# A change to a kernel

A Trainium2 kernel in raw Bass. Each change is traced through the code before it is run; then its result is given, and at the end why.

## The inputs

From the reference program:

~~~python
D_MODEL = 1024
BATCH = 1
SEQ = 256
DEPTH = 2
DEC_BATCH = 8
DEC_SEQ = 4
PAST_LEN = 2048
PAGE_SIZE = 128
N_MIXERS = 2
N_A_LAYERS = (DEPTH + 1) // 2
N_B_LAYERS = DEPTH // 2
CHUNK = 128
D_A = 2 * D_MODEL
N_GROUPS_A = 8
D_GROUP_A = D_A // N_GROUPS_A
D_B = D_MODEL
CONV_W = 3
PEER_HEADS = 8
N_KEYS = 128
N_EXPERTS = N_KEYS * N_KEYS
D_QUERY = 256
D_HALF = D_QUERY // 2
TOPK_HALF = 16
TOPK = 16
PEER_BLOCK = 256
EPS = 1e-6
kernel_name = "hybrid_gmlp_shortconv_peer_step"
_drawn_inputs = setup_inputs
def setup_inputs(seed: int = 0) -> dict:
    key = jax.random.key(seed)
    ks = jax.random.split(key, 20)
    f32 = jnp.float32
    nrm = lambda k, shape, scale: jax.random.normal(k, shape, f32) * scale
    return {
        "x_prompt": nrm(ks[0], (BATCH, SEQ, D_MODEL), 1.0),
        "x_sample": nrm(ks[1], (DEC_BATCH, DEC_SEQ, D_MODEL), 1.0),
        "state_conv": nrm(ks[2], (N_B_LAYERS, DEC_BATCH, CONV_W - 1, D_B), 0.5),
        "norm_mix": 1.0 + nrm(ks[3], (DEPTH, D_MODEL), 0.02),
        "norm_ffn": 1.0 + nrm(ks[4], (DEPTH, D_MODEL), 0.02),
        "norm_final": 1.0 + nrm(ks[5], (D_MODEL,), 0.02),
        "a_w_in": nrm(ks[6], (N_A_LAYERS, D_MODEL, 2 * D_A), D_MODEL ** -0.5),
        "a_ln_g": 1.0 + nrm(ks[7], (N_A_LAYERS, D_A), 0.02),
        "a_ln_b": nrm(ks[8], (N_A_LAYERS, D_A), 0.02),
        "a_w_s": nrm(ks[9], (N_A_LAYERS, N_GROUPS_A, CHUNK, CHUNK), CHUNK ** -0.5),
        "a_b_s": 1.0 + nrm(ks[10], (N_A_LAYERS, N_GROUPS_A, CHUNK), 0.02),
        "a_w_out": nrm(ks[11], (N_A_LAYERS, D_A, D_MODEL), D_A ** -0.5),
        "b_w_in": nrm(ks[12], (N_B_LAYERS, D_MODEL, 3 * D_B), D_MODEL ** -0.5),
        "b_conv_w": nrm(ks[13], (N_B_LAYERS, CONV_W, D_B), CONV_W ** -0.5),
        "b_w_out": nrm(ks[14], (N_B_LAYERS, D_B, D_MODEL), D_B ** -0.5),
        "peer_w_query": nrm(ks[15], (DEPTH, D_MODEL, PEER_HEADS * D_QUERY), D_MODEL ** -0.5),
        "peer_sub_keys": nrm(ks[16], (DEPTH, PEER_HEADS, 2, N_KEYS, D_HALF), D_HALF ** -0.5),
        "peer_expert_u": nrm(ks[17], (DEPTH, N_EXPERTS, D_MODEL), D_MODEL ** -0.5),
        "peer_expert_v": nrm(ks[18], (DEPTH, N_EXPERTS, D_MODEL), 0.5 * PEER_HEADS ** -0.5),
    }
def setup_inputs(seed=0):
    import zlib
    import numpy as np
    out = dict(_drawn_inputs(seed))
    spreads = {}
    factors = {'norm_ffn': 3.031, 'norm_final': 7.282, 'a_ln_g': 2.82, 'a_ln_b': 4.316}
    for name, (base, spread) in spreads.items():
        noise = np.random.default_rng([zlib.crc32(name.encode()), seed]).standard_normal(out[name].shape)
        drawn = base * np.exp(spread * noise) if base else spread * noise
        out[name] = __import__('jax').numpy.asarray(drawn.astype(out[name].dtype))
    for name, factor in factors.items():
        out[name] = (out[name] * factor).astype(out[name].dtype)
    return out
~~~

## The kernel

This version passes the check below. Parts that the changes do not touch are left out, as marked.

~~~python
from contextlib import ExitStack
import numpy as np
import concourse.bass as bass
from concourse import mybir
F32 = mybir.dt.float32
U32 = mybir.dt.uint32
ALU = mybir.AluOpType
ACT = mybir.ActivationFunctionType
AX_X = mybir.AxisListType.X
P = 128
D = 1024
KD = D // P
DA = 2 * D
KA = DA // P
LAYERS = 2
NT = 3
ROWS = [128, 128, 32]
COL = [0, 128, 256]
LCOL = [0, 0, 128]
TOK = 288
PASSES = [(0, (0,)), (0, (1, 2)), (1, (0,)), (1, (1, 2))]
WIDTH = [128, 160, 128, 160]
MAXW = max(WIDTH)
SB, SS = 8, 4
HEADS, NKEYS, TOPK = 8, 128, 16
HP = 2 * HEADS
EXPERTS = NKEYS * NKEYS
GROUPS = 8
EPS = 1e-6
WCOLS = 512
HALF = 8
URING, VRING = 8, 4
FOLD = P // 32
HEADS_OF = [HEADS, HEADS, HEADS // FOLD]
HEAD0 = [0, HEADS_OF[0], HEADS_OF[0] + HEADS_OF[1]]
LAYER_HEADS = sum(HEADS_OF)
NEG = -3.0e38
LAYER_CHUNKS = [
# ... lines 39 to 45 left out
CHUNKS = LAYER_CHUNKS[0] + LAYER_CHUNKS[1]
LAYER_CHUNK0 = [0, len(LAYER_CHUNKS[0])]
PASS_CHUNK0 = [sum(len(LAYER_CHUNKS[l]) for l, _ in PASSES[:n]) for n in range(len(PASSES))]
ROOTS = ([("mix", 0, t) for t in range(NT)] + [("ln", 0, 0), ("ffn", 0, 0), ("ln", 0, 1), ("ln", 0, 2),
         ("ffn", 0, 1), ("ffn", 0, 2), ("mix", 1, 0), ("ffn", 1, 0), ("mix", 1, 1), ("mix", 1, 2),
         ("ffn", 1, 1), ("ffn", 1, 2)] + [("final", 1, t) for t in range(NT)])
NORMS = [("mix", 0, 0), ("mix", 0, 1), ("mix", 0, 2), ("ffn", 0, 0), ("ffn", 0, 1), ("ffn", 0, 2),
# ... lines 53 to 81 left out
def trunk(nc, x_tok, w_chunks, gains, ln_gain, ln_bias, w_s, b_s, conv_w, conv_state, sub_keys,
          expert_u, expert_v, ident_c, iota_c, fold_c, tril_c, smask_c,
          y_tok, v_rows, conv_prompt, conv_sample):
    G = plan_groups()
    with ExitStack() as ctx:
        def sb(name, shape, dt=F32):
            return ctx.enter_context(nc.sbuf_tensor(name, shape, dt))
        def sem(name):
            return ctx.enter_context(nc.semaphore(name))
        x = [sb(f"x{t}", [P, D]) for t in range(NT)]
        xn = [sb(f"xn{t}", [P, D]) for t in range(NT)]
# ... lines 93 to 95 left out
        uring = sb("uring", [P, URING, D])
        vring = sb("vring", [P, VRING, D])
# ... lines 98 to 107 left out
        iota = sb("iota", [P, TOPK])
# ... lines 109 to 121 left out
        idx = sb("idx", [P, NT, HEADS * TOPK], U32)
        gate = sb("gate", [P, NT, HEADS * TOPK])
# ... lines 124 to 126 left out
        a_raw = sb("a_raw", [P, TOPK])
        a_gelu = sb("a_gelu", [P, TOPK])
        wgt = sb("wgt", [P, TOPK])
        sh = sb("sh", [P, 2, NKEYS])
        tv = sb("tv", [P, 2, TOPK])
        ti = sb("ti", [P, 2, TOPK], U32)
        tif = sb("tif", [P, 2, TOPK])
        cand = sb("cand", [P, TOPK, TOPK])
        cv = sb("cv", [P, TOPK])
        ci = sb("ci", [P, TOPK], U32)
        cpos = sb("cpos", [P, 2, TOPK], U32)
        cposf = sb("cposf", [P, 2, TOPK])
        pick = sb("pick", [P, 2, TOPK, TOPK])
        picked = sb("picked", [P, 2, TOPK])
        eidx = sb("eidx", [P, TOPK])
# ... lines 142 to 157 left out
        psum = ctx.enter_context(nc.psum_tensor("psum", [P, 8 * 512], F32))
        def bank(key, n=512, rows=P, at=0):
            b = G[key][1]
            return psum[0:rows, b * 512 + at:b * 512 + at + n]
# ... lines 162 to 168 left out
        scores_copied = sem("scores_copied")
# ... lines 170 to 173 left out
        routed = sem("routed")
        xn2_spread, idx2_ready = sem("xn2_spread"), sem("idx2_ready")
        staged = sem("staged")
        granted, granted_act, granted_dve = sem("granted"), sem("granted_act"), sem("granted_dve")
        u_landed = [sem(f"u_landed{r}") for r in range(URING)]
        v_landed = [sem(f"v_landed{r}") for r in range(VRING)]
        u_used, v_used = sem("u_used"), sem("v_used")
        exp_done, gelu_done, w_ready = sem("exp_done"), sem("gelu_done"), sem("w_ready")
        y_ready, conv_ready = sem("y_ready"), sem("conv_ready")
        v_rows_out, conv_out, y_out = sem("v_rows_out"), sem("conv_out"), sem("y_out")
        N_CONST = 8
        block = ctx.enter_context(nc.Block())
        def route_index(l, t):
            return (l * NT + t) * HEADS
        def head_index(l, t):
            return l * LAYER_HEADS + HEAD0[t]
        def wait_group(e, key):
            e.wait_ge(group_done, G[key][0] + 1)
        @block.sync
        def _(sp):
# ... lines 194 to 200 left out
            for n, (l, _) in enumerate(PASSES):
# ... lines 202 to 207 left out
                with sp.Fori(1 if n == 0 else 0, len(LAYER_CHUNKS[l]) // 2) as i:
                    for r in range(2):
                        sp.wait_ge(w_used, used + 2 * i + r - 1)
                        sp.dma_start(wring[:, r, :, :], w_chunks[first + 2 * i + r]).then_inc(w_landed[r], 16)
            sp.wait_ge(group_done, G[("s", 1, 2, 3)][0] + 1)
            sp.dma_start(gain[:, 0, :], gains[4:5, :].partition_broadcast(P)).then_inc(gain_landed, 16)
            for t in range(NT):
                sp.wait_ge(y_ready, t + 1)
                sp.dma_start(y_tok[COL[t]:COL[t] + ROWS[t], :], xn[t][0:ROWS[t], :]).then_inc(y_out, 16)
            sp.wait_ge(y_out, 16 * NT)
        @block.gpsimd
        def _(pool):
# ... lines 220 to 258 left out
            for l in range(LAYERS):
                for t in range(NT):
                    if t == 2:
                        pool.wait_ge(idx2_ready, l + 1)
                    H = HEADS_OF[t]
# ... lines 264 to 275 left out
            def open_group(key):
                before = G[key][4]
                if before is None:
                    return
                _, _, who, rank, _ = G[before]
                if who == "scores":
                    pe.wait_ge(scores_copied, route_index(before[1], before[2]) + 2 * before[3] + 2)
                else:
                    pe.wait_ge(vector_read if who == "vector" else scalar_read, rank)
            def scalar_has_read(key):
                pe.wait_ge(scalar_read, G[key][3])
# ... lines 287 to 299 left out
            def chunk(n):
                pe.wait_ge(w_landed[n % 2], 16 * (n // 2 + 1))
                return wring[:, n % 2, :, :]
            def chunk_used(key):
                wait_group(pe, key)
                pe.sem_inc(w_used, 1)
            def blocks(n, c0, columns, name, count):
                for c in range(count // 4):
                    w = chunk(c0 + c)
                    for j in range(4):
                        key = (name, n, 4 * c + j)
                        open_group(key)
                        for k in range(KD):
                            last = nc.tensor.matmul(bank(key, WIDTH[n]), w[:, k, j * P:(j + 1) * P],
                                                    xT[:, k, columns], start=(k == 0), stop=(k == KD - 1))
                        last.then_inc(group_done, 1)
                    chunk_used(key)
                return c0 + count // 4
# ... lines 318 to 339 left out
            def fold_sums(l):
                pe.wait_ge(v_used, TOPK * (l + 1) * LAYER_HEADS)
                for c in range(2):
                    key = ("fold", l, c)
                    open_group(key)
                    nc.tensor.matmul(bank(key, WCOLS, 32), fold[:, :], acc2[:, c * WCOLS:(c + 1) * WCOLS],
                                     start=True, stop=True).then_inc(group_done, 1)
# ... lines 347 to 352 left out
                transposes(l, "mix", tiles)
# ... lines 354 to 388 left out
                transposes(l, "ffn", tiles)
# ... lines 390 to 404 left out
        def _(act):
# ... lines 406 to 414 left out
            for b in range(SB):
                act.dma_start(ws2[SS * b:SS * b + SS, :, :], w_s[0:SS, :, 0:SS]).then_inc(ws2_landed, 16)
            act.dma_start(keys[:, :, :], sub_keys[0]).then_inc(keys_landed, 16)
            def read(key, out, func, n=512, rows=P):
                wait_group(act, key)
                nc.scalar.activation(out, bank(key, n, rows), func).then_inc(scalar_read, 1)
            def read_transposes(l, which, tiles):
                for t in tiles:
                    for j in range(2):
                        key = ("xT", l, which, t, j)
                        wait_group(act, key)
                        src = bank(key).rearrange("p (a b) -> p a b", b=P)[:, :, 0:ROWS[t]]
                        nc.scalar.copy(xT[:, 4 * j:4 * j + 4, COL[t]:COL[t] + ROWS[t]], src
                                       ).then_inc(scalar_read, 1)
            def roots(which, l, tiles):
                for t in tiles:
                    act.wait_ge(root_asked, ROOTS.index((which, l, t)) + 1)
                    nc.scalar.activation(root[0:ROWS[t], t:t + 1], root[0:ROWS[t], t:t + 1], ACT.Sqrt
                                         ).then_inc(root_taken, 1)
            def read_v(tiles):
                for c in range(4):
                    for t in tiles:
                        read(("v", c, t), v[t][0:ROWS[t], c * WCOLS:(c + 1) * WCOLS], ACT.Gelu_apprx_tanh,
                             rows=ROWS[t])
            def read_blocks(n, name, out, func, b0, b1):
                for b in range(b0, b1):
                    read((name, n, b), out[:, b, 0:WIDTH[n]], func, n=WIDTH[n])
            def spread_xn2():
                for f in range(1, FOLD):
                    nc.scalar.copy(xn[2][32 * f:32 * f + 32, :], xn[2][0:32, :]).then_inc(xn2_spread, 1)
            def weigh(l, t, i):
                g = head_index(l, t) + i
                scores = gate2[:, bass.ds(i * TOPK, TOPK)] if t == 2 else gate[:, t, bass.ds(i * TOPK, TOPK)]
                if not (isinstance(g, int) and g == 0):
                    act.wait_ge(w_ready, g)
                    act.sem_inc(granted_act, 1)
                act.wait_ge(u_used, TOPK * (g + 1))
                act.sem_inc(granted_act, 1)
                nc.scalar.activation(eexp[:, :], scores, ACT.Exp, accum_out=esum[:, :]).then_inc(exp_done, 1)
                nc.scalar.activation(a_gelu[:, :], a_raw[:, :], ACT.Gelu_apprx_tanh).then_inc(gelu_done, 1)
            roots("mix", 0, (0,))
# ... lines 456 to 463 left out
            read_blocks(0, "q", qT, ACT.Copy, 0, HP)
            act.dma_start(lng, ln_gain.partition_broadcast(P)).then_inc(ln_landed, 16)
            act.dma_start(lnb, ln_bias.partition_broadcast(P)).then_inc(ln_landed, 16)
            read_transposes(0, "mix", (1, 2))
            read_v((1, 2))
# ... lines 469 to 471 left out
            weigh(0, 0, 1)
            act.wait_ge(v_normed, NT)
            act.dma_start(v_rows, v[2][0:32, :]).then_inc(v_rows_out, 16)
            read_blocks(1, "mix", mT, ACT.Copy, 0, KA)
            weigh(0, 0, 2)
# ... lines 477 to 485 left out
            weigh(0, 1, 0)
            act.wait_ge(v_rows_out, 16)
            read_transposes(1, "mix", (0,))
            read_blocks(2, "bch", bchT, ACT.Copy, 0, 3 * KD)
# ... lines 490 to 527 left out
        def _(dve):
            steps = [0]
            def did(instruction):
                steps[0] += 1
                instruction.then_inc(step, 1)
                return steps[0]
            def after(n):
                dve.wait_ge(step, n)
            def ask_roots(tiles):
                after(steps[0])
                for t in tiles:
                    r = ROWS[t]
                    nc.vector.tensor_scalar(root[0:r, t:t + 1], msq[0:r, t:t + 1], EPS, None, ALU.add
                                            ).then_inc(root_asked, 1)
            def rstd_of(which, l, tiles):
                for t in tiles:
                    r = ROWS[t]
                    dve.wait_ge(root_taken, ROOTS.index((which, l, t)) + 1)
                    did(nc.vector.reciprocal(rstd[0:r, t:t + 1], root[0:r, t:t + 1]))
                after(steps[0])
            def norm_stats(tiles):
                for t in tiles:
                    r = ROWS[t]
                    did(nc.vector.scalar_tensor_tensor(
                        out=xn[t][0:r, :], in0=x[t][0:r, :], scalar=1.0 / D, in1=x[t][0:r, :],
                        op0=ALU.mult, op1=ALU.mult, accum_out=msq[0:r, t:t + 1]))
                ask_roots(tiles)
            def norm_apply(which, l, tiles):
                rstd_of(which, l, tiles)
                for t in tiles:
                    r = ROWS[t]
                    nc.vector.scalar_tensor_tensor(
                        out=xn[t][0:r, :], in0=x[t][0:r, :], scalar=rstd[0:r, t:t + 1],
                        in1=gain[0:r, 1 if which == "ffn" else 0, :], op0=ALU.mult, op1=ALU.mult
                    ).then_inc(y_ready if which == "final" else xn_ready, 1)
            def add_groups(name, l, tiles):
                for c in range(2):
                    for t in tiles:
                        key = (name, l, c) if name == "fold" else (name, l, c, t)
                        wait_group(dve, key)
                        r, s = ROWS[t], slice(c * WCOLS, (c + 1) * WCOLS)
                        nc.vector.tensor_tensor(x[t][0:r, s], x[t][0:r, s], bank(key, WCOLS, r), ALU.add
                                                ).then_inc(vector_read, 1)
                dve.wait_ge(vector_read, G[key][3])
            def ln_stats(tiles):
                for t in tiles:
                    r = ROWS[t]
                    dve.wait_ge(scalar_read, G[("v", 3, t)][3])
                    for c in range(4):
                        did(nc.vector.bn_stats(stats[0:r, t, c, :], v[t][0:r, c * WCOLS:(c + 1) * WCOLS]))
                    after(steps[0])
                    after(did(nc.vector.bn_aggr(mv[0:r, t, :], stats[0:r, t, :, :].rearrange("p a b -> p (a b)"))))
                    did(nc.vector.tensor_copy(msq[0:r, t:t + 1], mv[0:r, t, 1:2]))
                ask_roots(tiles)
            def ln_apply(tiles):
                rstd_of("ln", 0, tiles)
                dve.wait_ge(ln_landed, 32 if tiles == (0,) else 64)
                for t in tiles:
                    r = ROWS[t]
                    after(did(nc.vector.tensor_scalar(v[t][0:r, :], v[t][0:r, :], mv[0:r, t, 0:1],
                                                      rstd[0:r, t:t + 1], ALU.subtract, ALU.mult)))
                    after(did(nc.vector.tensor_tensor(v[t][0:r, :], v[t][0:r, :], lng[0:r, :], ALU.mult)))
                    nc.vector.tensor_tensor(v[t][0:r, :], v[t][0:r, :], lnb[0:r, :], ALU.add
                                            ).then_inc(v_normed, 1)
            def spatial_gate(n):
                dve.wait_ge(scalar_read, G[("mix", n, KA - 1)][3])
                w = WIDTH[n]
                nc.vector.tensor_tensor(uT[:, :, 0:w], uT[:, :, 0:w], mT[:, :, 0:w], ALU.mult
                                        ).then_inc(gated, 1)
            def short_conv(n, t):
                dve.wait_ge(scalar_read, G[("bch", n, 3 * KD - 1)][3])
                samples = n == 3
                if t == 0:
                    did(nc.vector.memset(zP[:, :, 0:2], 0.0))
                did(nc.vector.tensor_tensor(zP[:, :, 2 + t * P:2 + (t + 1) * P], cT[:, :, 0:P], hT[:, :, 0:P],
                                            ALU.mult))
                if samples:
                    did(nc.vector.tensor_copy(zS[:, :, :, 0:2], state[:, :, :, :]))
                    for k in range(KD):
                        c, h = (m[:, k, P:MAXW].rearrange("p (b s) -> p b s", s=SS) for m in (cT, hT))
                        did(nc.vector.tensor_tensor(zS[:, k, :, 2:6], c, h, ALU.mult))
                after(steps[0])
                for tap in range(3):
                    for k in range(KD):
                        pairs = [(gT[:, k, 0:P], zP[:, k, t * P + tap:t * P + tap + P])]
                        if samples:
                            pairs.append((gT[:, k, P:MAXW].rearrange("p (b s) -> p b s", s=SS),
                                          zS[:, k, :, tap:tap + SS]))
                        for dst, src in pairs:
                            w = convw[:, tap, k:k + 1]
                            if tap == 0:
                                did(nc.vector.tensor_scalar(dst, src, w, None, ALU.mult))
                            else:
                                did(nc.vector.scalar_tensor_tensor(out=dst, in0=src, scalar=w, in1=dst,
                                                                   op0=ALU.mult, op1=ALU.add))
                    after(steps[0])
                w = WIDTH[n]
                nc.vector.tensor_tensor(gT[:, :, 0:w], gT[:, :, 0:w], bT[:, :, 0:w], ALU.mult).then_inc(gated, 1)
                if samples:
                    nc.vector.tensor_copy(cpn[:, :, :], zP[:, :, 256:258])
                    nc.vector.tensor_copy(csn[:, :, :, :], zS[:, :, :, 4:6])
                    dve.drain().then_inc(conv_ready, 1)
            def route(l, t, i):
                R = ROWS[t]
                V = nc.vector
                def top16(values, best, where):
                    V.max(best[:, 0:8], values)
                    dve.drain()
                    V.max_index(where[:, 0:8], best[:, 0:8], values)
                    dve.drain()
                    V.match_replace(values, best[:, 0:8], values, NEG)
                    dve.drain()
                    V.max(best[:, 8:16], values)
                    dve.drain()
                    V.max_index(where[:, 8:16], best[:, 8:16], values)
                def halves():
                    b0 = G[("s", l, t, 0)][1] * 512
                    V.tensor_copy(sh[0:R, :, :].rearrange("p a b -> p (a b)"),
                                  psum[0:R, bass.ds(b0 + i * 2 * NKEYS, 2 * NKEYS)]).then_inc(scores_copied, 1)
                    dve.drain()
                    for op in range(5):
                        for p in range(2):
                            s, b, w = sh[0:R, p, :], tv[0:R, p, :], ti[0:R, p, :]
                            if op == 0:
                                V.max(b[:, 0:8], s)
                            elif op == 1:
                                V.max_index(w[:, 0:8], b[:, 0:8], s)
                            elif op == 2:
                                V.match_replace(s, b[:, 0:8], s, NEG)
                            elif op == 3:
                                V.max(b[:, 8:16], s)
                            else:
                                V.max_index(w[:, 8:16], b[:, 8:16], s)
                        dve.drain()
                def candidates():
                    V.tensor_copy(tif[0:R, :, :], ti[0:R, :, :])
                    V.tensor_tensor(cand[0:R, :, :],
                                    tv[0:R, 0, :].unsqueeze(2).to_broadcast([R, TOPK, TOPK]),
                                    tv[0:R, 1:2, :].to_broadcast([R, TOPK, TOPK]), ALU.add)
                    dve.drain()
                    top16(cand[0:R, :, :].rearrange("p a b -> p (a b)"), cv[0:R, :], ci[0:R, :])
                    dve.drain()
                def positions():
                    V.tensor_scalar(gate[0:R, t, bass.ds(i * TOPK, TOPK)], cv[0:R, :], cv[0:R, 0:1], None,
                                    ALU.subtract)
                    V.tensor_single_scalar(cpos[0:R, 0, :], ci[0:R, :], 4, ALU.logical_shift_right)
                    V.tensor_single_scalar(cpos[0:R, 1, :], ci[0:R, :], TOPK - 1, ALU.bitwise_and)
                    dve.drain()
                    V.tensor_copy(cposf[0:R, :, :], cpos[0:R, :, :])
                    dve.drain()
                def keys_of():
                    for p in range(2):
                        V.tensor_tensor(pick[0:R, p, :, :],
                                        cposf[0:R, p, :].unsqueeze(2).to_broadcast([R, TOPK, TOPK]),
                                        iota[0:R, :].unsqueeze(1).to_broadcast([R, TOPK, TOPK]), ALU.is_equal)
                    dve.drain()
                    for p in range(2):
                        V.tensor_tensor(pick[0:R, p, :, :], pick[0:R, p, :, :],
                                        tif[0:R, p:p + 1, :].to_broadcast([R, TOPK, TOPK]), ALU.mult)
                    dve.drain()
                    V.tensor_reduce(picked[0:R, :, :].rearrange("p a b -> p (a b)"),
                                    pick[0:R, :, :, :].rearrange("p a b c -> p (a b) c"), AX_X, ALU.add)
                    dve.drain()
                def finish():
                    V.scalar_tensor_tensor(out=eidx[0:R, :], in0=picked[0:R, 0, :], scalar=float(NKEYS),
                                           in1=picked[0:R, 1, :], op0=ALU.mult, op1=ALU.add)
                    dve.drain()
                    V.tensor_scalar(idx[0:R, t, bass.ds(i * TOPK, TOPK)], eidx[0:R, :], float(l * EXPERTS), None,
                                    ALU.add).then_inc(routed, 1)
                return [halves, candidates, positions, keys_of, finish]
            def gather_head(l, t, i, u, vv, beside=None):
                g = head_index(l, t) + i
                into = acc2 if t == 2 else x[t]
                for k in range(TOPK):
                    if u:
                        dve.wait_ge(u_landed[k % URING], 16 * (TOPK // URING * g + k // URING + 1))
                        nc.vector.scalar_tensor_tensor(
                            out=uring[:, k % URING, :], in0=uring[:, k % URING, :], scalar=1.0, in1=xn[t][:, :],
                            op0=ALU.mult, op1=ALU.mult, accum_out=a_raw[:, k:k + 1]).then_inc(u_used, 1)
                    if vv:
                        n = TOPK * (g - 1) + k
                        if not (isinstance(n, int) and n == 0):
                            dve.wait_ge(v_used, n)
                        dve.wait_ge(v_landed[k % VRING], 16 * (TOPK // VRING * (g - 1) + k // VRING + 1))
                        nc.vector.scalar_tensor_tensor(
                            out=into[:, :], in0=vring[:, k % VRING, :], scalar=wgt[:, k:k + 1], in1=into[:, :],
                            op0=ALU.mult, op1=ALU.add).then_inc(v_used, 1)
                    for f in (beside or {}).get(k, ()):
                        f()
                if u:
                    dve.wait_ge(exp_done, g + 1)
                    nc.vector.reciprocal(erec[:, :], esum[:, :])
                    dve.drain()
                    dve.wait_ge(gelu_done, g + 1)
                    if vv:
                        dve.wait_ge(v_used, TOPK * g)
                    nc.vector.scalar_tensor_tensor(out=wgt[:, :], in0=a_gelu[:, :], scalar=erec[:, 0:1],
                                                   in1=eexp[:, :], op0=ALU.mult, op1=ALU.mult
                                                   ).then_inc(w_ready, 1)
                    dve.wait_ge(w_ready, g + 1)
            def heads(l, t, first, stop, routes=None, extra=None):
                def beside(i):
                    at = {k: list(f) for k, f in (extra or {}).items()}
                    for m, (rl, rt, rh) in enumerate(routes(i) if routes else ()):
                        for n, f in enumerate(route(rl, rt, rh)):
                            at.setdefault(1 + 7 * m + n, []).append(f)
                    return at
                if stop - first == 1:
                    gather_head(l, t, first, True, first > 0, beside(first))
                else:
                    with dve.Fori(first, stop) as i:
                        gather_head(l, t, i, True, True, beside(i))
            def scores_ready(l, t):
                wait_group(dve, ("s", l, t, 3))
# ... lines 742 to 754 left out
            for g in range(GROUPS):
                nc.vector.copy_predicated(wsm[:, g, :], tril[:, :], zeros[:, :])
                nc.vector.copy_predicated(wsm2[:, g, :, :], smask[:, :, :],
                                          ws2[:, g:g + 1, :].to_broadcast([32, SB, SS]))
            dve.drain().then_inc(ws_ready, 1)
            ln_stats((0,))
            ln_apply((0,))
# ... lines 762 to 769 left out
            dve.drain()
            dve.wait_ge(xn_ready, NORMS.index(("ffn", 0, 0)) + 1)
            heads(0, 0, 0, 1, lambda i: [(0, 0, 1), (0, 0, 2)], {15: [lambda: ln_stats((1, 2))]})
            heads(0, 0, 1, 2, lambda i: [(0, 0, 3), (0, 0, 4)], {0: [lambda: ln_apply((1, 2))]})
            heads(0, 0, 2, 3, lambda i: [(0, 0, 5), (0, 0, 6)], {6: [lambda: spatial_gate(1)]})
            heads(0, 0, 3, 4, lambda i: [(0, 0, 7)],
# ... lines 776 to 778 left out
            heads(0, 0, 5, HEADS, lambda i: [(0, 1, 2 * i - 10), (0, 1, 2 * i - 9)])
            gather_head(0, 0, HEADS, False, True)
            dve.wait_ge(v_used, TOPK * head_index(0, 1))
            dve.wait_ge(gain_landed, 64)
            heads(0, 1, 0, 1, lambda i: [(0, 1, 6), (0, 1, 7)], {0: [lambda: norm_stats((0,))]})
            scores_ready(0, 2)
            heads(0, 1, 1, 2, lambda i: [(0, 2, 0), (0, 2, 1)], {0: [lambda: norm_apply("mix", 1, (0,))]})
            heads(0, 1, 2, 3, lambda i: [(0, 2, 2), (0, 2, 3)],
                  {0: [lambda: short_conv(2, 0)],
                   15: [lambda: add_groups("out", 1, (0,)), lambda: norm_stats((0,))]})
            heads(0, 1, 3, 4, lambda i: [(0, 2, 4), (0, 2, 5)], {0: [lambda: norm_apply("ffn", 1, (0,))]})
            heads(0, 1, 4, 5, lambda i: [(0, 2, 6), (0, 2, 7)])
            scores_ready(1, 0)
            heads(0, 1, 5, HEADS, lambda i: [(1, 0, 2 * i - 10), (1, 0, 2 * i - 9)])
            def spread_samples():
                n = HEADS_OF[2] * TOPK
                for f in range(FOLD):
                    for dst, src in ((idx2, idx), (gate2, gate)):
                        nc.vector.tensor_copy(dst[32 * f:32 * f + 32, :], src[0:32, 2, f * n:(f + 1) * n])
                dve.drain().then_inc(idx2_ready, 1)
            spread_samples()
            gather_head(0, 1, HEADS, False, True)
            dve.wait_ge(xn2_spread, FOLD - 1)
            heads(0, 2, 0, 1, lambda i: [(1, 0, 6), (1, 0, 7)])
            heads(0, 2, 1, 2)
            gather_head(0, 2, HEADS_OF[2], False, True)
            dve.wait_ge(xn_ready, NORMS.index(("ffn", 1, 0)) + 1)
            heads(1, 0, 0, 1, None,
                  {1: [lambda: add_groups("fold", 0, (2,)), lambda: norm_stats((1, 2)),
# ... lines 808 to 813 left out
            heads(1, 0, 5, HEADS, lambda i: [(1, 1, 2 * i - 10), (1, 1, 2 * i - 9)])
            gather_head(1, 0, HEADS, False, True)
            dve.wait_ge(v_used, TOPK * head_index(1, 1))
            dve.wait_ge(gain_landed, 80)
            heads(1, 1, 0, 1, lambda i: [(1, 1, 6), (1, 1, 7)], {0: [lambda: norm_stats((0,))]})
            scores_ready(1, 2)
            heads(1, 1, 1, 2, lambda i: [(1, 2, 0), (1, 2, 1)], {0: [lambda: norm_apply("final", 1, (0,))]})
            heads(1, 1, 2, 5, lambda i: [(1, 2, 2 * i - 2), (1, 2, 2 * i - 1)])
            heads(1, 1, 5, HEADS)
            spread_samples()
            gather_head(1, 1, HEADS, False, True)
            dve.wait_ge(v_used, TOPK * head_index(1, 2))
            dve.wait_ge(xn2_spread, 2 * (FOLD - 1))
            heads(1, 2, 0, 1, None, {0: [lambda: norm_stats((1,))]})
# ... lines 828 to 832 left out
_OUTS = {"y_tok": (TOK, D), "v_rows": (32, DA), "conv_prompt": (P, KD, 2), "conv_sample": (P, KD, SB, 2)}
def kernel(x_prompt, x_sample, state_conv, norm_mix, norm_ffn, norm_final,
# ... lines 835 to 842 left out
    a = {
# ... lines 844 to 858 left out
        "iota_c": np.tile(np.arange(TOPK, dtype=np.float32), (P, 1)),
# ... lines 860 to 866 left out
    for name, arr in a.items():
        arrays[name + "_dram"] = arr = np.ascontiguousarray(arr)
        aps[name] = nc.dram_tensor(name + "_dram", arr.shape, mybir.dt.from_np(arr.dtype), kind="ExternalInput").ap()
    for name, shape in _OUTS.items():
        aps[name] = nc.dram_tensor(name + "_dram", shape, F32, kind="ExternalOutput").ap()
# ... lines 872 to 879 left out
~~~

## The check

Each version is built for the chip and then run in the instruction-level simulator with its race detector on. The run must end, and the outputs must be finite and agree with the reference within bounds. A version can fail by a data race, a semaphore race, a deadlock, NaN or inf, wrong values, a read of memory that it has not written, or a refusal by the build. The simulator fills memory that was never written with NaN and refuses most reads of bytes that still belong to an earlier tile. The race detector takes semaphore waits and drains, with what follows from them, as order. Queue order serves between TensorE's matmuls and transposes, except in the row-tile case below; on another engine it does not order a compute instruction's write after an earlier compute instruction's read, whatever the distance. It also counts as data races, when nothing orders them, two engines on one PSUM bank and 32-partition quadrant, reads included; two matmuls from different row tiles of one tiling mode into one bank and quadrant; and two Pool instructions in which different Q7 cores both read or both write the same 16 partitions, the cores being counted from each operand's start partition. A wait on an engine's compute instruction covers its earlier compute instructions. Most reads of SBUF or PSUM bytes last written under another tensor's name are refused, padding included.

## Change 1, to the kernel above

~~~diff
--- before.py
+++ after.py
@@ -127,18 +127,19 @@
         a_raw = sb("a_raw", [P, TOPK])
         a_gelu = sb("a_gelu", [P, TOPK])
         wgt = sb("wgt", [P, TOPK])
-        sh = sb("sh", [P, 2, NKEYS])
-        tv = sb("tv", [P, 2, TOPK])
-        ti = sb("ti", [P, 2, TOPK], U32)
-        tif = sb("tif", [P, 2, TOPK])
-        cand = sb("cand", [P, TOPK, TOPK])
-        cv = sb("cv", [P, TOPK])
-        ci = sb("ci", [P, TOPK], U32)
-        cpos = sb("cpos", [P, 2, TOPK], U32)
-        cposf = sb("cposf", [P, 2, TOPK])
-        pick = sb("pick", [P, 2, TOPK, TOPK])
-        picked = sb("picked", [P, 2, TOPK])
-        eidx = sb("eidx", [P, TOPK])
+        pick = sb("pick", [P, 4 * TOPK, TOPK])
+        work = pick[:, :, :].rearrange("p a b -> p (a b)")
+        sh = work[:, 0:4 * NKEYS].rearrange("p (a b) -> p a b", b=NKEYS)
+        cand = work[:, 4 * NKEYS:8 * NKEYS].rearrange("p (m a b) -> p m a b", a=TOPK, b=TOPK)
+        tv = sb("tv", [P, 4, TOPK])
+        ti = sb("ti", [P, 4, TOPK], U32)
+        tif = sb("tif", [P, 4, TOPK])
+        cv = sb("cv", [P, 2, TOPK])
+        ci = sb("ci", [P, 2, TOPK], U32)
+        cpos = sb("cpos", [P, 2, 2, TOPK], U32)
+        cposf = sb("cposf", [P, 4 * TOPK])
+        picked = sb("picked", [P, 2, 2, TOPK])
+        eidx = sb("eidx", [P, 2, TOPK])
         eexp = sb("eexp", [P, TOPK])
         esum = sb("esum", [P, 1])
         erec = sb("erec", [P, 1])
@@ -178,7 +179,8 @@
         u_landed = [sem(f"u_landed{r}") for r in range(URING)]
         v_landed = [sem(f"v_landed{r}") for r in range(VRING)]
         u_used, v_used = sem("u_used"), sem("v_used")
-        exp_done, gelu_done, w_ready = sem("exp_done"), sem("gelu_done"), sem("w_ready")
+        exp_done, w_ready = sem("exp_done"), sem("w_ready")
+        gelu_half_done, gelu_done = sem("gelu_half_done"), sem("gelu_done")
         y_ready, conv_ready = sem("y_ready"), sem("conv_ready")
         v_rows_out, conv_out, y_out = sem("v_rows_out"), sem("conv_out"), sem("y_out")
         N_CONST = 8
@@ -448,10 +450,17 @@
                 if not (isinstance(g, int) and g == 0):
                     act.wait_ge(w_ready, g)
                     act.sem_inc(granted_act, 1)
-                act.wait_ge(u_used, TOPK * (g + 1))
-                act.sem_inc(granted_act, 1)
+                if t == 2:
+                    act.wait_ge(idx2_ready, l + 1)
+                else:
+                    act.wait_ge(routed, route_index(l, t) + i + 1)
+                    act.sem_inc(granted_act, 1)
                 nc.scalar.activation(eexp[:, :], scores, ACT.Exp, accum_out=esum[:, :]).then_inc(exp_done, 1)
-                nc.scalar.activation(a_gelu[:, :], a_raw[:, :], ACT.Gelu_apprx_tanh).then_inc(gelu_done, 1)
+                for h, done in enumerate((gelu_half_done, gelu_done)):
+                    act.wait_ge(u_used, TOPK * g + (h + 1) * HALF)
+                    act.sem_inc(granted_act, 1)
+                    c = slice(h * HALF, (h + 1) * HALF)
+                    nc.scalar.activation(a_gelu[:, c], a_raw[:, c], ACT.Gelu_apprx_tanh).then_inc(done, 1)
             roots("mix", 0, (0,))
             read_transposes(0, "mix", (0,))
             roots("mix", 0, (1, 2))
@@ -630,113 +639,121 @@
             def route(l, t, i):
                 R = ROWS[t]
                 V = nc.vector
-                def top16(values, best, where):
-                    V.max(best[:, 0:8], values)
-                    dve.drain()
-                    V.max_index(where[:, 0:8], best[:, 0:8], values)
-                    dve.drain()
-                    V.match_replace(values, best[:, 0:8], values, NEG)
-                    dve.drain()
-                    V.max(best[:, 8:16], values)
-                    dve.drain()
-                    V.max_index(where[:, 8:16], best[:, 8:16], values)
-                def halves():
+                sides = [(sh[0:R, m, :], tv[0:R, m, :], ti[0:R, m, :]) for m in range(4)]
+                both = [(cand[0:R, m, :, :].rearrange("p a b -> p (a b)"), cv[0:R, m, :], ci[0:R, m, :])
+                        for m in range(2)]
+                def copy_scores():
                     b0 = G[("s", l, t, 0)][1] * 512
                     V.tensor_copy(sh[0:R, :, :].rearrange("p a b -> p (a b)"),
-                                  psum[0:R, bass.ds(b0 + i * 2 * NKEYS, 2 * NKEYS)]).then_inc(scores_copied, 1)
-                    dve.drain()
-                    for op in range(5):
-                        for p in range(2):
-                            s, b, w = sh[0:R, p, :], tv[0:R, p, :], ti[0:R, p, :]
-                            if op == 0:
-                                V.max(b[:, 0:8], s)
-                            elif op == 1:
-                                V.max_index(w[:, 0:8], b[:, 0:8], s)
-                            elif op == 2:
-                                V.match_replace(s, b[:, 0:8], s, NEG)
-                            elif op == 3:
-                                V.max(b[:, 8:16], s)
-                            else:
-                                V.max_index(w[:, 8:16], b[:, 8:16], s)
-                        dve.drain()
+                                  psum[0:R, bass.ds(b0 + i * 2 * NKEYS, 4 * NKEYS)]).then_inc(scores_copied, 2)
+                    dve.drain()
+                def first8(lists):
+                    for values, best, _ in lists:
+                        V.max(best[:, 0:8], values)
+                    dve.drain()
+                    for values, best, where in lists:
+                        V.max_index(where[:, 0:8], best[:, 0:8], values)
+                    dve.drain()
+                def next8(lists):
+                    for values, best, _ in lists:
+                        V.match_replace(values, best[:, 0:8], values, NEG)
+                    dve.drain()
+                    for values, best, _ in lists:
+                        V.max(best[:, 8:16], values)
+                    dve.drain()
+                    for values, best, where in lists:
+                        V.max_index(where[:, 8:16], best[:, 8:16], values)
                 def candidates():
+                    dve.drain()
                     V.tensor_copy(tif[0:R, :, :], ti[0:R, :, :])
-                    V.tensor_tensor(cand[0:R, :, :],
-                                    tv[0:R, 0, :].unsqueeze(2).to_broadcast([R, TOPK, TOPK]),
-                                    tv[0:R, 1:2, :].to_broadcast([R, TOPK, TOPK]), ALU.add)
-                    dve.drain()
-                    top16(cand[0:R, :, :].rearrange("p a b -> p (a b)"), cv[0:R, :], ci[0:R, :])
+                    for m in range(2):
+                        V.tensor_tensor(cand[0:R, m, :, :],
+                                        tv[0:R, 2 * m, :].unsqueeze(2).to_broadcast([R, TOPK, TOPK]),
+                                        tv[0:R, 2 * m + 1:2 * m + 2, :].to_broadcast([R, TOPK, TOPK]), ALU.add)
                     dve.drain()
                 def positions():
-                    V.tensor_scalar(gate[0:R, t, bass.ds(i * TOPK, TOPK)], cv[0:R, :], cv[0:R, 0:1], None,
-                                    ALU.subtract)
-                    V.tensor_single_scalar(cpos[0:R, 0, :], ci[0:R, :], 4, ALU.logical_shift_right)
-                    V.tensor_single_scalar(cpos[0:R, 1, :], ci[0:R, :], TOPK - 1, ALU.bitwise_and)
-                    dve.drain()
-                    V.tensor_copy(cposf[0:R, :, :], cpos[0:R, :, :])
-                    dve.drain()
-                def keys_of():
-                    for p in range(2):
-                        V.tensor_tensor(pick[0:R, p, :, :],
-                                        cposf[0:R, p, :].unsqueeze(2).to_broadcast([R, TOPK, TOPK]),
-                                        iota[0:R, :].unsqueeze(1).to_broadcast([R, TOPK, TOPK]), ALU.is_equal)
-                    dve.drain()
-                    for p in range(2):
-                        V.tensor_tensor(pick[0:R, p, :, :], pick[0:R, p, :, :],
-                                        tif[0:R, p:p + 1, :].to_broadcast([R, TOPK, TOPK]), ALU.mult)
-                    dve.drain()
-                    V.tensor_reduce(picked[0:R, :, :].rearrange("p a b -> p (a b)"),
-                                    pick[0:R, :, :, :].rearrange("p a b c -> p (a b) c"), AX_X, ALU.add)
+                    dve.drain()
+                    V.tensor_tensor(gate[0:R, t, bass.ds(i * TOPK, 2 * TOPK)].rearrange("p (a b) -> p a b", b=TOPK),
+                                    cv[0:R, :, :], cv[0:R, :, 0:1].to_broadcast([R, 2, TOPK]), ALU.subtract)
+                    V.tensor_single_scalar(cpos[0:R, :, 0, :], ci[0:R, :, :], 4, ALU.logical_shift_right)
+                    V.tensor_single_scalar(cpos[0:R, :, 1, :], ci[0:R, :, :], TOPK - 1, ALU.bitwise_and)
+                    dve.drain()
+                    V.tensor_copy(cposf[0:R, :], cpos[0:R, :, :, :].rearrange("p a b c -> p (a b c)"))
+                    dve.drain()
+                def compare():
+                    V.tensor_tensor(pick[0:R, :, :], cposf[0:R, :].unsqueeze(2).to_broadcast([R, 4 * TOPK, TOPK]),
+                                    iota[0:R, :].unsqueeze(1).to_broadcast([R, 4 * TOPK, TOPK]), ALU.is_equal)
+                    dve.drain()
+                def choose():
+                    q = pick[0:R, :, :].rearrange("p (m k) j -> p m k j", k=TOPK)
+                    V.tensor_tensor(q, q, tif[0:R, :, :].unsqueeze(2).to_broadcast([R, 4, TOPK, TOPK]), ALU.mult)
                     dve.drain()
                 def finish():
-                    V.scalar_tensor_tensor(out=eidx[0:R, :], in0=picked[0:R, 0, :], scalar=float(NKEYS),
-                                           in1=picked[0:R, 1, :], op0=ALU.mult, op1=ALU.add)
-                    dve.drain()
-                    V.tensor_scalar(idx[0:R, t, bass.ds(i * TOPK, TOPK)], eidx[0:R, :], float(l * EXPERTS), None,
-                                    ALU.add).then_inc(routed, 1)
-                return [halves, candidates, positions, keys_of, finish]
+                    V.tensor_reduce(picked[0:R, :, :, :].rearrange("p a b c -> p (a b c)"), pick[0:R, :, :],
+                                    AX_X, ALU.add)
+                    dve.drain()
+                    V.scalar_tensor_tensor(out=eidx[0:R, :, :], in0=picked[0:R, :, 0, :], scalar=float(NKEYS),
+                                           in1=picked[0:R, :, 1, :], op0=ALU.mult, op1=ALU.add)
+                    dve.drain()
+                    V.tensor_scalar(idx[0:R, t, bass.ds(i * TOPK, 2 * TOPK)],
+                                    eidx[0:R, :, :].rearrange("p a b -> p (a b)"), float(l * EXPERTS), None,
+                                    ALU.add).then_inc(routed, 2)
+                return [copy_scores, lambda: first8(sides), lambda: next8(sides), candidates,
+                        lambda: first8(both), lambda: next8(both), positions, compare, choose, finish]
             def gather_head(l, t, i, u, vv, beside=None):
                 g = head_index(l, t) + i
                 into = acc2 if t == 2 else x[t]
-                for k in range(TOPK):
-                    if u:
-                        dve.wait_ge(u_landed[k % URING], 16 * (TOPK // URING * g + k // URING + 1))
-                        nc.vector.scalar_tensor_tensor(
-                            out=uring[:, k % URING, :], in0=uring[:, k % URING, :], scalar=1.0, in1=xn[t][:, :],
-                            op0=ALU.mult, op1=ALU.mult, accum_out=a_raw[:, k:k + 1]).then_inc(u_used, 1)
-                    if vv:
-                        n = TOPK * (g - 1) + k
-                        if not (isinstance(n, int) and n == 0):
-                            dve.wait_ge(v_used, n)
-                        dve.wait_ge(v_landed[k % VRING], 16 * (TOPK // VRING * (g - 1) + k // VRING + 1))
-                        nc.vector.scalar_tensor_tensor(
-                            out=into[:, :], in0=vring[:, k % VRING, :], scalar=wgt[:, k:k + 1], in1=into[:, :],
-                            op0=ALU.mult, op1=ALU.add).then_inc(v_used, 1)
-                    for f in (beside or {}).get(k, ()):
-                        f()
-                if u:
-                    dve.wait_ge(exp_done, g + 1)
+                def reduce_u(k):
+                    dve.wait_ge(u_landed[k % URING], 16 * (TOPK // URING * g + k // URING + 1))
+                    nc.vector.scalar_tensor_tensor(
+                        out=uring[:, k % URING, :], in0=uring[:, k % URING, :], scalar=1.0, in1=xn[t][:, :],
+                        op0=ALU.mult, op1=ALU.mult, accum_out=a_raw[:, k:k + 1]).then_inc(u_used, 1)
+                def weights():
+                    dve.wait_ge(exp_done, g)
                     nc.vector.reciprocal(erec[:, :], esum[:, :])
                     dve.drain()
-                    dve.wait_ge(gelu_done, g + 1)
-                    if vv:
-                        dve.wait_ge(v_used, TOPK * g)
+                    dve.wait_ge(gelu_done, g)
                     nc.vector.scalar_tensor_tensor(out=wgt[:, :], in0=a_gelu[:, :], scalar=erec[:, 0:1],
                                                    in1=eexp[:, :], op0=ALU.mult, op1=ALU.mult
                                                    ).then_inc(w_ready, 1)
-                    dve.wait_ge(w_ready, g + 1)
-            def heads(l, t, first, stop, routes=None, extra=None):
+                    dve.wait_ge(w_ready, g)
+                def add_v(k):
+                    n = TOPK * (g - 1) + k
+                    if not (isinstance(n, int) and n == 0):
+                        dve.wait_ge(v_used, n)
+                    dve.wait_ge(v_landed[k % VRING], 16 * (TOPK // VRING * (g - 1) + k // VRING + 1))
+                    nc.vector.scalar_tensor_tensor(
+                        out=into[:, :], in0=vring[:, k % VRING, :], scalar=wgt[:, k:k + 1], in1=into[:, :],
+                        op0=ALU.mult, op1=ALU.add).then_inc(v_used, 1)
+                if vv:
+                    dve.wait_ge(gelu_half_done, g)
+                for k in range(TOPK):
+                    if u:
+                        reduce_u(k)
+                    if vv and k == 1:
+                        weights()
+                        add_v(0)
+                    if vv and k:
+                        add_v(k)
+                    for f in (beside or {}).get(k, ()):
+                        f()
+            def heads(l, t, first, stop, routes=None, extra=None, each=1):
                 def beside(i):
                     at = {k: list(f) for k, f in (extra or {}).items()}
-                    for m, (rl, rt, rh) in enumerate(routes(i) if routes else ()):
-                        for n, f in enumerate(route(rl, rt, rh)):
-                            at.setdefault(1 + 7 * m + n, []).append(f)
+                    if routes:
+                        for n, f in enumerate(route(*routes(i))):
+                            at.setdefault(2 + n + n // 3, []).append(f)
                     return at
                 if stop - first == 1:
                     gather_head(l, t, first, True, first > 0, beside(first))
-                else:
+                elif each == 1:
                     with dve.Fori(first, stop) as i:
                         gather_head(l, t, i, True, True, beside(i))
+                else:
+                    with dve.Fori(first // each, stop // each) as j:
+                        for m in range(each):
+                            i = j * each + m
+                            gather_head(l, t, i, True, True, beside(i) if m == each - 1 else None)
             def scores_ready(l, t):
                 wait_group(dve, ("s", l, t, 3))
             dve.wait_ge(x_landed, 16 * NT)
@@ -769,37 +786,38 @@
                 f()
             dve.drain()
             dve.wait_ge(xn_ready, NORMS.index(("ffn", 0, 0)) + 1)
-            heads(0, 0, 0, 1, lambda i: [(0, 0, 1), (0, 0, 2)], {15: [lambda: ln_stats((1, 2))]})
-            heads(0, 0, 1, 2, lambda i: [(0, 0, 3), (0, 0, 4)], {0: [lambda: ln_apply((1, 2))]})
-            heads(0, 0, 2, 3, lambda i: [(0, 0, 5), (0, 0, 6)], {6: [lambda: spatial_gate(1)]})
-            heads(0, 0, 3, 4, lambda i: [(0, 0, 7)],
+            heads(0, 0, 0, 1, lambda i: (0, 0, 2), {15: [lambda: ln_stats((1, 2))]})
+            heads(0, 0, 1, 2, lambda i: (0, 0, 4), {0: [lambda: ln_apply((1, 2))]})
+            heads(0, 0, 2, 3, lambda i: (0, 0, 6), {6: [lambda: spatial_gate(1)]})
+            heads(0, 0, 3, 4, None,
                   {15: [lambda: add_groups("out", 0, (1, 2)), lambda: norm_stats((1, 2))]})
             heads(0, 0, 4, 5, None, {0: [lambda: norm_apply("ffn", 0, (1, 2))]})
             scores_ready(0, 1)
-            heads(0, 0, 5, HEADS, lambda i: [(0, 1, 2 * i - 10), (0, 1, 2 * i - 9)])
+            heads(0, 0, 5, HEADS, lambda i: (0, 1, 2 * i - 10))
             gather_head(0, 0, HEADS, False, True)
             dve.wait_ge(v_used, TOPK * head_index(0, 1))
             dve.wait_ge(gain_landed, 64)
-            heads(0, 1, 0, 1, lambda i: [(0, 1, 6), (0, 1, 7)], {0: [lambda: norm_stats((0,))]})
+            heads(0, 1, 0, 1, lambda i: (0, 1, 6), {0: [lambda: norm_stats((0,))]})
             scores_ready(0, 2)
-            heads(0, 1, 1, 2, lambda i: [(0, 2, 0), (0, 2, 1)], {0: [lambda: norm_apply("mix", 1, (0,))]})
-            heads(0, 1, 2, 3, lambda i: [(0, 2, 2), (0, 2, 3)],
+            heads(0, 1, 1, 2, lambda i: (0, 2, 0), {0: [lambda: norm_apply("mix", 1, (0,))]})
+            heads(0, 1, 2, 3, lambda i: (0, 2, 2),
                   {0: [lambda: short_conv(2, 0)],
                    15: [lambda: add_groups("out", 1, (0,)), lambda: norm_stats((0,))]})
-            heads(0, 1, 3, 4, lambda i: [(0, 2, 4), (0, 2, 5)], {0: [lambda: norm_apply("ffn", 1, (0,))]})
-            heads(0, 1, 4, 5, lambda i: [(0, 2, 6), (0, 2, 7)])
+            heads(0, 1, 3, 4, lambda i: (0, 2, 4), {0: [lambda: norm_apply("ffn", 1, (0,))]})
+            heads(0, 1, 4, 5, lambda i: (0, 2, 6))
             scores_ready(1, 0)
-            heads(0, 1, 5, HEADS, lambda i: [(1, 0, 2 * i - 10), (1, 0, 2 * i - 9)])
-            def spread_samples():
+            heads(0, 1, 5, HEADS, lambda i: (1, 0, 2 * i - 10))
+            def spread_samples(l):
                 n = HEADS_OF[2] * TOPK
+                dve.wait_ge(routed, route_index(l, 2) + HEADS)
                 for f in range(FOLD):
                     for dst, src in ((idx2, idx), (gate2, gate)):
                         nc.vector.tensor_copy(dst[32 * f:32 * f + 32, :], src[0:32, 2, f * n:(f + 1) * n])
                 dve.drain().then_inc(idx2_ready, 1)
-            spread_samples()
+            spread_samples(0)
             gather_head(0, 1, HEADS, False, True)
             dve.wait_ge(xn2_spread, FOLD - 1)
-            heads(0, 2, 0, 1, lambda i: [(1, 0, 6), (1, 0, 7)])
+            heads(0, 2, 0, 1, lambda i: (1, 0, 6))
             heads(0, 2, 1, 2)
             gather_head(0, 2, HEADS_OF[2], False, True)
             dve.wait_ge(xn_ready, NORMS.index(("ffn", 1, 0)) + 1)
@@ -811,16 +829,15 @@
             heads(1, 0, 3, 4, None, {15: [lambda: add_groups("out", 1, (1, 2)), lambda: norm_stats((1, 2))]})
             heads(1, 0, 4, 5, None, {0: [lambda: norm_apply("ffn", 1, (1, 2))]})
             scores_ready(1, 1)
-            heads(1, 0, 5, HEADS, lambda i: [(1, 1, 2 * i - 10), (1, 1, 2 * i - 9)])
+            heads(1, 0, 5, HEADS, lambda i: (1, 1, 2 * i - 10))
             gather_head(1, 0, HEADS, False, True)
             dve.wait_ge(v_used, TOPK * head_index(1, 1))
             dve.wait_ge(gain_landed, 80)
-            heads(1, 1, 0, 1, lambda i: [(1, 1, 6), (1, 1, 7)], {0: [lambda: norm_stats((0,))]})
+            heads(1, 1, 0, 1, lambda i: (1, 1, 6), {0: [lambda: norm_stats((0,))]})
             scores_ready(1, 2)
-            heads(1, 1, 1, 2, lambda i: [(1, 2, 0), (1, 2, 1)], {0: [lambda: norm_apply("final", 1, (0,))]})
-            heads(1, 1, 2, 5, lambda i: [(1, 2, 2 * i - 2), (1, 2, 2 * i - 1)])
-            heads(1, 1, 5, HEADS)
-            spread_samples()
+            heads(1, 1, 1, 2, lambda i: (1, 2, 0), {0: [lambda: norm_apply("final", 1, (0,))]})
+            heads(1, 1, 2, HEADS, lambda i: (1, 2, i - 1), each=2)
+            spread_samples(1)
             gather_head(1, 1, HEADS, False, True)
             dve.wait_ge(v_used, TOPK * head_index(1, 2))
             dve.wait_ge(xn2_spread, 2 * (FOLD - 1))
~~~

### Trace

1. Hunks in order.
 - Scratch: `pick` becomes [P, 64, 16]; `sh` and `cand` become views of its columns 0:512 and 512:1024. `tv`, `ti`, `tif`, `cv`, `ci`, `cpos`, `cposf`, `picked` and `eidx` double, to hold two heads.
 - Semaphores: `gelu_half_done` is new.
 - `weigh`: the exp waits on `routed` or `idx2_ready`; the gelu is split into columns 0:8 and 8:16.
 - `route`: two heads per call in ten steps; `scores_copied` and `routed` rise by 2.
 - `gather_head`: the weights of head g-1 are formed inside head g at k = 1; the tail waits go, including `v_used >= TOPK*g`.
 - `heads`: one pair per call, placed at `2 + n + n // 3`; `each=2` is new.
 - Call sites: pair indices change; `spread_samples(l)` waits on `routed`.

2. Does the aliasing lose data? The work area is 64*16 = 1024 floats: `sh` takes 4*128, `cand` takes 2*256. `candidates` writes only the upper half. `compare` overwrites both halves. The last reads are `max_index` on `sh`, before the drain opening `candidates`, and `max_index` on `cand`, before the drain opening `positions`. The next `copy_scores` overwrites `pick` after `tensor_reduce` read it, and `finish` has `dve.drain()` behind that reduce. All views carry the one tensor's name, and rows 0:R are written before they are read. This closes on those drains.

3. Are the steps ordered inside? In `first8`, max, drain, max_index, drain. In `next8`, match_replace, drain, max, drain, max_index, with the closing drain at the head of the following step. Pieces of `gather_head` run between the steps, but they touch none of this scratch. `tif` is next rewritten after a drain behind `choose`. Closed.

4. Indices. The flat score order is head, side, key, so `sh` row m is head m//2, side m%2. `candidates` uses `tv` rows 2m and 2m+1. `cpos[:, head, side, k]` flattens to head*32 + side*16 + k, and `choose` splits it by 16 into m = 2*head + side, matching `tif`. `picked` [2,2,16] follows the same order, and `eidx` [2,16] fills 32 columns of `idx` from i*16. The values are right.

5. Is the `choose` operand legal? The broadcast has three free dims (4, 16, 16) with step 0 in the middle. The Trainium skill gives tensor_tensor three 3-D patterns, and its operand rule takes partitions from dim 0 and a separate channel count. Three free dims fit. The gate subtraction has shape [R,2,16] on each side, also fitting.

6. Does the 512-wide PSUM read cross a bank? It starts at b0 + i*256. The calls pass i = 0, 2, 4, 6: `2 * i - 10` for 5..7 gives 0, 2, 4, with 6 in the next call. Each read is exactly one 2 KiB bank. `open_group` waits for `route_index + 2*c + 2`, which the +2 of pair c supplies.

7. Is every pair routed once, in order? Layer 0, tile 0: pair 0 comes from the setup (its caller is left out, ending in `f()`), then 2, 4, 6 in heads 0, 1, 2. Tile 1: 0, 2, 4, then 6. Tile 2: 0, 2, 4, 6 in heads 1 to 4. (1,0): 0, 2, 4, then 6. (1,1) likewise. (1,2): 0, then `Fori(1, 4)` with i = 2j+1 and `i - 1` = 2, 4, 6. The total is 48 and follows `route_index`. Steps land at k = 2,3,4,6,7,8,10,11,12,14, all below 16. The (1,2) copies come later than before, the last at i = 7, k = 2; it needs nothing from layer-1 tile-2 experts.

8. `weigh`, head 0: no `w_ready` wait; `routed >= 1` is met by the first +2. Middle head 9 (tile 1, i = 1): `routed >= 8+2`, raised in the tile-0 loop. Gate columns are written two drains before the `routed` increment. Tile 2 waits `idx2_ready`, incremented by a drain after `gate2` is written. `eexp`, `esum` and `a_gelu` are rewritten only after `w_ready >= g`. Closed.

9. Can `a_raw` be overwritten under the gelu? Head g begins with `gelu_half_done >= g`, so columns 0 and 1 are free. `weights()` at k = 1 waits `gelu_done >= g`, and only then do k = 2..15 follow. In a head without V (heads 8, 16, 18), the preceding flush made the same waits with that g. Closed.

10. What replaces the removed `v_used` wait before `wgt` is rewritten? The last reader is `add_v(15)` of the previous trip on the same engine. Queue order does not serve there. But `weights()` has reciprocal, `dve.drain()`, then the write, and that drain covers the reader. `erec`'s earlier reader is covered by `dve.wait_ge(w_ready, g)`. Then `w_ready >= g` orders the write before `add_v(0)`. Accumulation stays ordered by `v_used >= n`.

11. Other orders lost with the tail waits: `norm_stats((0,))` in (0,1,0) writes `xn[0]`, last read by tile 0's reductions. The flush waits `gelu_done >= 8`, which stands on `u_used >= 128`. `norm_stats((1,2))` in (1,0,0) likewise stands on 18 heads. Reads of the new `xn[1]` in tile 1 follow many drains after `norm_apply`. `rstd` rewrites after head 1 are separated by the drain of `weights`; the one in head 1, in `ln_apply((1, 2))`, has the drains of `route` in head 0 before it.

12. Does the delay form a cycle? Head g needs `weigh(g-1)`, which needs `w_ready >= g-1` and `u_used` up to 16g, both from head g-1. `weigh(g)` needs `w_ready >= g`, at k = 1 of head g, after the extra at k = 0. For head 1 that extra is `ln_apply`; it needs roots, and the old `weigh(0,0,1)` also ended only after that extra, so roots behind it would have hung already. Extras at 6 and 15 come after k = 1. U gathers run ahead of V by one more consumption; slot reuse for `add_v(0)` needs only earlier V additions. The Pool order is partly left out.

13. `spread_samples(0)` waits 16+8 = 24, already 30 by then; `spread_samples(1)` waits 40+8 = 48, the exact total. Pool's waits and any reader of `granted_act`, which now gets more increments, are left out.

14. The +2: the Trainium skill lists compute semaphores as incrementing by 1 and states no refusal for other values; a larger step already exists for DMA. A small doubt remains. Space grows from 1264 to 1504 floats, 960 bytes per partition.

15. Weighing: no printed line leaves an unordered access or a cycle. The riskiest new access is the `wgt` write without its `v_used` wait, closed by `dve.drain()` in `weights`. Next is `a_raw` columns 0 and 1, closed by `gelu_half_done`. The forecast is a pass, with the unseen Pool lines and the +2 as remaining doubt.

Verdict before the run: it passes the check (chance of passing: 80 in 100).

### Result

The version passed the check.

## Why change 1 passed

A near version failed with a data race:

~~~text
RaceCondition: Single-core race (core 0)
READ(idx) without proper synchronization with prior op WRITE(idx) which is DVE instruction #2386, but this READ is only synchronized with DVE instructions through #2385.
Prior Instruction I-10020 : DVE TensorScalarPtr out=[dt.uint32@idx_set:R[DVE_tmp_10018][[384, 32], [1, 32]]] in=[dt.float32@eidx_set:[[32, 32], [1, 32]], 16384] op0=AluOpType.add reverse0=False op1=AluOpType.bypass reverse1=False apply_transpose=False is_tensor_scalar_addr=False is_scalar_tensor_tensor=False is_tensor_tensor_scan=False negate_second_output=False  update:S[routed]+=2
[cut]
~~~

From that version to this one:

~~~diff
--- before.py
+++ after.py
@@ -808,11 +808,12 @@
             scores_ready(1, 0)
             heads(0, 1, 5, HEADS, lambda i: (1, 0, 2 * i - 10))
-            def spread_samples():
+            def spread_samples(l):
                 n = HEADS_OF[2] * TOPK
+                dve.wait_ge(routed, route_index(l, 2) + HEADS)
                 for f in range(FOLD):
                     for dst, src in ((idx2, idx), (gate2, gate)):
                         nc.vector.tensor_copy(dst[32 * f:32 * f + 32, :], src[0:32, 2, f * n:(f + 1) * n])
                 dve.drain().then_inc(idx2_ready, 1)
-            spread_samples()
+            spread_samples(0)
             gather_head(0, 1, HEADS, False, True)
             dve.wait_ge(xn2_spread, FOLD - 1)
@@ -837,5 +838,5 @@
             heads(1, 1, 1, 2, lambda i: (1, 2, 0), {0: [lambda: norm_apply("final", 1, (0,))]})
             heads(1, 1, 2, HEADS, lambda i: (1, 2, i - 1), each=2)
-            spread_samples()
+            spread_samples(1)
             gather_head(1, 1, HEADS, False, True)
             dve.wait_ge(v_used, TOPK * head_index(1, 2))
~~~

The easiest place to break is the end of `heads(1, 1, 2, HEADS, lambda i: (1, 2, i - 1), each=2)`. Its last trip routes pair 6 of layer 1, tile 2, and `finish` falls at k = 2 + 9 + 3 = 14 of head 7. Only `reduce_u(15)` and `add_v(15)` follow. The latter waits for `v_used` through `add_v(14)`, issued before `finish`. The old per-head tail, with `dve.drain()` after the reciprocal, is gone, so no later drain covers the `idx` write before `spread_samples` copies it on the same engine.

The near version lacked `dve.wait_ge(routed, route_index(l, 2) + HEADS)`. Its message names a write of 32 rows at a register offset, adding 16384 and updating `S[routed]+=2`: layer 1, tile 2, in a loop. The reader, likely the `idx` copy of `spread_samples` at f = 3, which reads the columns 96:128 that pair 6 writes, was ordered only through #2385, one short of #2386.

The wait asks for (1*3+2)*8 + 8 = 48, reached only by the last of the 24 increments of 2. The deciding rule comes from the message: a read after a write on the Vector engine needs a wait or drain that covers the write. The Trainium skill's VectorE page likewise denies that queue order makes it safe, though it measured that one intervening op removed staleness; the chip effect is not run.

The trace in hindsight. The forecast was right. Step 13 holds the deciding count, "48, the exact total", but treats it as arithmetic: no step asks what orders the last `idx` write before the copy, and step 15 ranks `wgt` riskiest instead.

Step 8, "two drains before the `routed` increment", is false: after the gate write come two drains in `positions`, one in `compare`, one in `choose` and two in `finish`, six in all. Step 9's list "(heads 8, 16, 18)" omits 26 and 34, which also run without V after a flush.

The pass settles for the checker step 14's doubt about +2 and the left-out Pool waits and `granted_act` reader of steps 12 and 13.

To carry over. When a change removes a per-iteration drain or moves a write to the end of a loop's last trip, check which wait or drain covers that write before the next reader on the same Vector queue.
